# A change to a kernel

A Trainium2 kernel in raw Bass. Each change is traced through the code before it is run; then its result is given, and at the end why.

## The inputs

From the reference program:

~~~python
D_MODEL = 1024
BATCH = 1
SEQ = 1024
DEPTH = 1
DEC_BATCH = 8
DEC_SEQ = 16
PAST_LEN = 1024
CHUNK = 64
N_HEADS = 8
HEAD_DIM = 64
ATTN_W = N_HEADS * HEAD_DIM
N_IDX_HEADS = 8
IDX_DIM = 64
TOPK_MAX = 256
CONV_CH = 512
CONV_K = 31
FFN_HIDDEN = -(-8 * D_MODEL // (3 * 256)) * 256
NUM_BUCKETS = 32
MAX_DISTANCE = 128
Q_BLOCK = 128
EPS = 1e-6
NEG = -1e30
IN_SIZES = (ATTN_W, ATTN_W, ATTN_W, N_IDX_HEADS * IDX_DIM, IDX_DIM, N_IDX_HEADS, 2 * CONV_CH, D_MODEL, D_MODEL)
IN_COLS = 3 * ATTN_W + N_IDX_HEADS * IDX_DIM + IDX_DIM + N_IDX_HEADS + 2 * CONV_CH + 2 * D_MODEL
kernel_name = "hybrid_dsa_conformer_stream_step"
_drawn_inputs = setup_inputs
def setup_inputs(seed: int = 0) -> dict:
    key = jax.random.key(seed)
    ks = jax.random.split(key, 26)
    f32 = jnp.float32
    def nrm(k, shape, scale):
        return jax.random.normal(k, shape, f32) * scale
    def gain(k, shape):
        return 1.0 + 0.05 * jax.random.normal(k, shape, f32)
    return {
        "x_prompt": nrm(ks[0], (BATCH, SEQ, D_MODEL), 1.0),
        "x_sample": nrm(ks[1], (DEC_BATCH, DEC_SEQ, D_MODEL), 1.0),
        "cache_k": nrm(ks[2], (DEPTH, DEC_BATCH, PAST_LEN, N_HEADS, HEAD_DIM), 1.0),
        "cache_v": nrm(ks[3], (DEPTH, DEC_BATCH, PAST_LEN, N_HEADS, HEAD_DIM), 1.0),
        "cache_idx_k": nrm(ks[4], (DEPTH, DEC_BATCH, PAST_LEN, IDX_DIM), 1.0),
        "state_conv": nrm(ks[5], (DEPTH, DEC_BATCH, CONV_K - 1, CONV_CH), 0.5),
        "rel_bias": nrm(ks[6], (NUM_BUCKETS, N_HEADS), 0.5),
        "norm_mix_g": gain(ks[7], (DEPTH, D_MODEL)),
        "w_in": nrm(ks[8], (DEPTH, D_MODEL, IN_COLS), D_MODEL ** -0.5),
        "q_norm_g": gain(ks[9], (DEPTH, HEAD_DIM)),
        "k_norm_g": gain(ks[10], (DEPTH, HEAD_DIM)),
        "idx_k_norm_g": gain(ks[11], (DEPTH, IDX_DIM)),
        "conv_dw_w": nrm(ks[12], (DEPTH, CONV_K, 1, CONV_CH), CONV_K ** -0.5),
        "conv_dw_b": nrm(ks[13], (DEPTH, CONV_CH), 0.02),
        "conv_ln_g": gain(ks[14], (DEPTH, CONV_CH)),
        "conv_ln_b": nrm(ks[15], (DEPTH, CONV_CH), 0.02),
        "w_conv_out": nrm(ks[16], (DEPTH, CONV_CH, D_MODEL), CONV_CH ** -0.5),
        "w_attn_out": nrm(ks[17], (DEPTH, ATTN_W, D_MODEL), ATTN_W ** -0.5),
        "w_out": nrm(ks[18], (DEPTH, D_MODEL, D_MODEL), D_MODEL ** -0.5),
        "norm_ffn_g": gain(ks[19], (DEPTH, D_MODEL)),
        "w_ffn_gate": nrm(ks[20], (DEPTH, D_MODEL, FFN_HIDDEN), D_MODEL ** -0.5),
        "w_ffn_up": nrm(ks[21], (DEPTH, D_MODEL, FFN_HIDDEN), D_MODEL ** -0.5),
        "w_ffn_down": nrm(ks[22], (DEPTH, FFN_HIDDEN, D_MODEL), FFN_HIDDEN ** -0.5),
    }
def setup_inputs(seed=0):
    import zlib
    import numpy as np
    out = dict(_drawn_inputs(seed))
    spreads = {}
    factors = {'q_norm_g': 8.0, 'conv_dw_b': 4.082, 'conv_ln_g': 2.869, 'conv_ln_b': 7.909}
    for name, (base, spread) in spreads.items():
        noise = np.random.default_rng([zlib.crc32(name.encode()), seed]).standard_normal(out[name].shape)
        drawn = base * np.exp(spread * noise) if base else spread * noise
        out[name] = __import__('jax').numpy.asarray(drawn.astype(out[name].dtype))
    for name, factor in factors.items():
        out[name] = (out[name] * factor).astype(out[name].dtype)
    return out
~~~

## The kernel

This version passes the check below. Parts that the changes do not touch are left out, as marked.

~~~python
import math
from contextlib import ExitStack
import numpy as np
import concourse.bass as bass
from concourse import mybir
F32 = mybir.dt.float32
F32R = mybir.dt.float32r
I32 = mybir.dt.int32
U16 = mybir.dt.uint16
U8 = mybir.dt.uint8
ALU = mybir.AluOpType
ACT = mybir.ActivationFunctionType
AX = mybir.AxisListType
P = 128
D = 1024
NP = 1024
NS, QS = 8, 16
PAST = 1024
NTOK = NP + NS * QS
NT = NTOK // P
PB = NP // P
G = 384
NG = NTOK // G
H, HD = 8, 64
HP = H // 2
AW = H * HD
CH = 512
CT = CH // P
# ... lines 29 to 33 left out
TOPK = 256
# ... lines 35 to 38 left out
LS = PAST + NS * QS
# ... lines 40 to 45 left out
NSEL = PB - 1
UW = UP + NS * US
SLAB = 53184
CONVO = 17088
# ... lines 50 to 58 left out
class Chain:
    def __init__(self, eng, sem):
        self.eng, self.sem, self.n, self.base, self.i, self.per = eng, sem, 0, 0, None, 0
    def add(self, ins):
        ins.then_inc(self.sem, 1)
        self.n += 1
    def loop(self, i, per):
        self.base, self.n, self.i, self.per = self.base + self.n, 0, i, per
    def done(self, trips):
        assert self.n == self.per, (self.n, self.per)
# ... lines 69 to 72 left out
    def link(self, ins):
        self.add(ins)
        self.wait()
def build(nc, A, O):
    with ExitStack() as ctx:
# ... lines 78 to 83 left out
        def take(n, off=None):
            if off is None:
                off = at[0]
                at[0] += n
            return place(n, off, F32)
        def take_r(n, off):
            return place(n, off, F32R)
        def place(n, off, dtype):
            assert off + n <= SLAB
            bufs[0] += 1
            return nc.alloc_sbuf_tensor_at(f"buf{bufs[0]}", [P, n], dtype, offset=sbuf0 + 4 * off)[:]
# ... lines 95 to 98 left out
        o_gmix = at[0]
        gmix = take(D)
# ... lines 101 to 112 left out
        cw = small[:, 72:72 + CT * CK].rearrange("p (j k) -> p j k", j=CT)
# ... lines 114 to 135 left out
        scoreS = take(LS)
        uT = take(CT * UW).rearrange("p (j t) -> p j t", j=CT)
        o_w = at[0]
        iqT = take(HP * NTOK, o_q).rearrange("p (c t) -> p c t", c=HP)
        wiq = take(KD * IDXC, o_k).rearrange("p (k c) -> p k c", k=KD)
        xb = take(3 * D, o_w).rearrange("p (s d) -> p s d", s=3)
        hb = take(3 * D, o_w + 3 * D).rearrange("p (s d) -> p s d", s=3)
        o = o_w + 6 * D
        ikcT = take(4 * PAST, o_w + 8 * PAST).rearrange("p (s t) -> p s t", s=4)
# ... lines 145 to 147 left out
        rl = take(2 * LS, o_w + CONVO + NTOK).rearrange("p (s t) -> p s t", s=2)
        ikwN = take(NT * 72, o_w + 3 * LS).rearrange("p (t c) -> p t c", t=NT)
        ikn = take(NT * P, o_w + 3 * LS + NT * 72).rearrange("p (t c) -> p t c", t=NT)
        assert 3 * LS + NT * 72 + NT * P <= 6 * D
# ... lines 152 to 159 left out
        ikwT = take(NTOK, o)
        o += NTOK
        hits = [place(LS, o_gmix + LS // 4 * e, U8) for e in range(2)]
        hit = hits[0]
        upto = place(LS, o_gmix + LS // 4, U16)
        o = o_gmix + 3 * LS // 4
        thr = place(NSEL, o, I32)
# ... lines 167 to 173 stand in the diff
        wcol = take(4 * KD * P, o_k).rearrange("p (s k c) -> p s k c", s=4, k=KD)
        wcollo = take_r(4 * KD * P, o_k).rearrange("p (s k c) -> p s k c", s=4, k=KD)
        wcolhi = take_r(4 * KD * P, o_q).rearrange("p (s k c) -> p s k c", s=4, k=KD)
        gb = take(2 * NTOK, o_w + KD * NTOK).rearrange("p (s t) -> p s t", s=2)
        wqkv = [take(KD * AW, o_w + KD * NTOK + 2 * NTOK).rearrange("p (k c) -> p k c", k=KD),
                take(KD * AW, o_w).rearrange("p (k c) -> p k c", k=KD)]
        o = o_w + KD * AW
        hs = take(3 * D, o).rearrange("p (s k t) -> p s k t", s=3, k=KD)
        raw = take(3 * AW, o + 3 * D).rearrange("p (s c) -> p s c", s=3)
        qn = take(3 * AW, o + 3 * D + 3 * AW).rearrange("p (s c) -> p s c", s=3)
        sqc = take(2 * CT * G, o_w + 5 * HALF).rearrange("p (s j t) -> p s j t", s=2, j=CT)
        o = o_w + CONVO
        sigb = take(NTOK, o).rearrange("p (c t) -> p c t", c=NG)
        acc = take(NTOK, o)
        acc_pool = take(NTOK, o_w + (KD + 2) * NTOK + KD * AW)
        tap = take(NTOK, o + 2 * NTOK)
        acopy = take(NTOK, o + NTOK).rearrange("p (c t) -> p c t", c=NG)
# ... lines 191 to 196 stand in the diff
        std = scoreS
        onehot = take(RN, o_w + CONVO + NTOK)
        relb = take(H, o_w + CONVO + NTOK + RN)
        brow = take(RN, o_w + CONVO + NTOK + RN + H)
        bfar = take(1, o_w + CONVO + NTOK + 2 * RN + H)
        vN = take(NT * AW, o_h).rearrange("p (t c) -> p t c", t=NT)
        attnT = qT
        pT = take(4 * LS, o_h + NT * AW).rearrange("p (s t) -> p s t", s=4)
        ring = [o_w + HALF * e for e in (0, 1, 2, 3, 5, 6)]
        kcT = [take(HALF, o).rearrange("p (c t) -> p c t", c=HP) for o in ring]
        vc = [take(HALF, o).rearrange("p (k c) -> p k c", k=4) for o in ring]
        near = take(H * 2 * P, o_w + 4 * HALF).rearrange("p (h j) -> p h j", h=H)
        o = o_w + 6 * HALF
        maskS = [take(LS, o + 2 * D), take(LS, o_w + (KD + 2) * NTOK + KD * AW)]
        qbd = [take(P, b).rearrange("p (c m) -> p c m", c=HP) for b in (o_w + CONVO + D, o + 2 * D + LS)]
        nb = [take(2 * P, b) for b in (o_w + (KD + 3) * NTOK + KD * AW, o_w + CONVO + 2 * NTOK + D)]
        assert o + 2 * D + LS + P <= o_w + (KD + 2) * NTOK + KD * AW and D + P <= NTOK
        assert (KD + 3) * NTOK + KD * AW + 2 * P <= CONVO
        biasS = take(LS, o_w + CONVO + NTOK)
        lp = [take(NP, b) for b in (o_w + CONVO + 2 * NTOK, o_w + CONVO, o_g, o_gmix)]
        assert NP <= 2 * AW
# ... lines 218 to 221 left out
        o = o_w + 2 * KD * P + 4 * G
        wab = take(2 * KD * P, o).rearrange("p (s k c) -> p s k c", s=2, k=KD)
        gt = take(4 * NTOK, o + 2 * KD * P).rearrange("p (s g t) -> p s g t", s=2, g=2)
        part = take(2 * 2 * G, o_w + 2 * KD * P).rearrange("p (s g t) -> p s g t", s=2, g=2)
        attnhi = take_r(HP * NTOK, o_h).rearrange("p (c t) -> p c t", c=HP)
        attnlo = take_r(HP * NTOK, o_h + NT * AW).rearrange("p (c t) -> p c t", c=HP)
        chi = take_r(CT * NTOK, o_s).rearrange("p (j t) -> p j t", j=CT)
        clo = take_r(CT * UW, o_w - CT * UW).rearrange("p (j t) -> p j t", j=CT)[:, :, 0:NTOK]
        wabhi = take_r(2 * KD * P, o_w).rearrange("p (s k c) -> p s k c", s=2, k=KD)
        wablo = take_r(2 * KD * P, o).rearrange("p (s k c) -> p s k c", s=2, k=KD)
        wout = take(KD * D, o_w + 5 * LS + 2 * KD * P + 4 * NTOK).rearrange("p (k c) -> p k c", k=KD)
        hs2 = take(3 * D, o_w - 3 * D).rearrange("p (s k t) -> p s k t", s=3, k=KD)
        xs = take(3 * D, o_w + KD * NTOK).rearrange("p (s d) -> p s d", s=3)
        x1 = take(NT * D, o_h).rearrange("p (t d) -> p t d", t=NT)
        h2hi = take_r(KD * NTOK, o_w).rearrange("p (k t) -> p k t", k=KD)
        h2lo = take_r(KD * NTOK, o_q).rearrange("p (k t) -> p k t", k=KD)
        o = o_s
        wraw = take(2 * 2 * D, o).rearrange("p (s n) -> p s n", s=2)
        wguhi = take_r(2 * 2 * D, o + 4 * D).rearrange("p (s n) -> p s n", s=2)
        sg = take(2 * G, o + 8 * D).rearrange("p (s t) -> p s t", s=2)
        fhi = take_r(2 * G, o + 8 * D + 2 * G).rearrange("p (s t) -> p s t", s=2)
        flo = take_r(2 * G, o + 8 * D + 4 * G).rearrange("p (s t) -> p s t", s=2)
        assert o + 8 * D + 6 * G <= o_w
        o = o_w + KD * NTOK
        ys = take(3 * D, o).rearrange("p (s d) -> p s d", s=3)
        wgulo = take_r(2 * 2 * D, o + 3 * D).rearrange("p (s n) -> p s n", s=2)
        wdraw = take(2 * D, o + 7 * D).rearrange("p (s n) -> p s n", s=2)
        wdlo = take_r(2 * D, o + 7 * D).rearrange("p (s n) -> p s n", s=2)
        wdhi = take_r(2 * D, o + 9 * D).rearrange("p (s n) -> p s n", s=2)
        select = [(score[b], (b + 1) * P) for b in range(2, PB)] + [(scoreS, LS)]
        units = [(b, h) for b in range(PB) for h in range(H)]
        s = {}
        def S(name):
            if name not in s:
                s[name] = sem(name)
            return s[name]
# ... lines 258 to 261 left out
        NGLU, NCOL = 2 * CT, 2 * CT + 2 * KD
        POOL_TAPS = CK // 2
        N = len(units)
        before = {10: 0, 13: 1, 16: 2, 19: 3, 22: 4, 25: 5, 27: 6, 29: 7}
# ... lines 266 to 278 left out
        unit_step = [i for i, (kind, x) in enumerate(steps) for e in range(2 if kind == "prompt" else 1)]
# ... lines 280 to 288 left out
            logits_free.append(sum(2 if kind == "prompt" else 1 for kind, x in steps[:j + 1]))
        def step(i, kind):
            return steps[i][1] if 0 <= i < len(steps) and steps[i][0] == kind else None
        def first_unit(i):
            if not 0 <= i < len(steps):
                return None
            kind, x = steps[i]
            return ("prompt", 2 * x, unit_p[2 * x]) if kind == "prompt" else ("sample", x, unit_s[x])
# ... lines 297 to 302 stand in the diff
                sp.dma_start(dst, src).then_inc(S("const_in"), 16)
            sp.dma_start(ident, A["ident"]).then_inc(S("first_in"), 16)
            sp.dma_start(gmix, A["norm_mix_g"].partition_broadcast(P)).then_inc(S("first_in"), 16)
            for j in range(3):
                sp.dma_start(xb[:, j], A["x"][tok(j), :]).then_inc(S(f"x_in{j}"), 16)
            const(relb[0:NB], A["rel_bias"])
            const(onehot[0:NB], A["onehot"])
            const(wiq, A["w_iq"])
# ... lines 311 to 395 left out
            for h in range(H):
                r = slice(h * QS, (h + 1) * QS)
                sp.dma_start(biasS[r, PAST - P:PAST], skewed(h)[0:QS, 0:P]).then_inc(S("biasS_in"), 16)
                sp.dma_start(biasS[r, PAST:LS].rearrange("p (s q) -> p s q", s=NS),
# ... lines 400 to 415 left out
            def mask_in(st_):
                if st_ >= 2:
                    sp.wait_ge(S("biased"), unit_s[st_ - 2] + 1)
                sp.dma_start(maskS[st_ % 2], A["mask_scr"][st_ * QS:(st_ + 1) * QS].unsqueeze(0)
                             .to_broadcast([H, QS, LS])).then_inc(S(f"maskS_in{st_ % 2}"), 16)
# ... lines 421 to 460 left out
            def gu_in(ct, e):
                sp.dma_start(wraw[:, e], w_tile(ct)[:, 0:2 * D]).then_inc(S(f"wgu_in{e}"), 16)
# ... lines 463 to 477 left out
            def pair_in(g, i, first=False):
                for e in range(2):
# ... lines 480 to 485 left out
                    sp.dma_start(wdraw[:, e], w_tile(i * 2 + e)[:, 2 * D:3 * D]).then_inc(S(f"wd_in{e}"), 16)
# ... lines 487 to 507 left out
        def _(pe):
# ... lines 509 to 559 left out
            for b in range(2, PB):
                L = (b + 1) * P
# ... lines 562 to 628 left out
            def project(c, i, before):
                for j in range(3):
# ... lines 631 to 637 left out
                    if j == 0 and before is not None:
                        bc, bt = before
                        if bc < 2:
                            turn(bc, bt, 2, bc == 0 and isinstance(bt, int) and bt < 3)
# ... lines 642 to 655 left out
            def layer_sums(k, c):
                if k == 0:
                    pe.wait_ge(S("conv_made"), CT)
                    if c:
                        pe.wait_ge(S("d_made"), CT * c)
# ... lines 661 to 664 left out
                for j in range(CT):
                    l = mm(bank(5 + k, G), ones, cT[:, j, tok(c, G)] if k == 0 else sqc[:, c % 2, j],
                           start=j == 0, stop=j == CT - 1)
                l.then_inc(S("csum_done" if k == 0 else "sqsum_done"), 1)
            def rows(h):
                return slice(64 * (h % 2), 64 * (h % 2) + 64)
            def logits(i, p):
                b, c = divmod(p, HP)
                L = (b + 1) * P
                if i:
                    pe.wait_ge(S("biased"), logits_free[i])
                for o0 in range(0, L, 512):
                    w = min(512, L - o0)
                    for e in range(2):
                        l = mm(logit_banks(p, e)[:, o0:o0 + w], qT[rows(e), c, tok(b)], kT[rows(e), c, o0:o0 + w])
                        if o0 + w == L:
                            l.then_inc(S("qk_done"), 1)
            def logits_s(st_):
                pe.wait_ge(S("qbd_made"), 2 * (st_ + 1))
                pe.wait_ge(S("biased"), unit_s[st_])
                for n, (o0, w) in enumerate(((0, 512), (512, 512), (PAST, P))):
# ... lines 686 to 692 left out
            def turn_p(unit):
                kind, x, u = unit
                if u:
                    pe.wait_ge(S("pT_made"), u)
                if kind == "prompt":
                    pe.wait_ge(S("p_made"), x + 1)
                    for k in range(units[x][0] + 1):
                        l = nc.tensor.transpose(bank(4, w=2)[:, tok(k)], lp[x % 4][:, tok(k)], ident)
                else:
                    pe.wait_ge(S("exp_done"), u + 1)
                    for k in range(9):
                        if k == 8:
                            pe.wait_ge(S("attn_made"), attended_by[unit_step[u]])
                        l = nc.tensor.transpose(bank(4, w=2)[:, tok(k)] if k < 8 else bank(7, P), lpS[:, tok(k)], ident)
                l.then_inc(S("p_turned"), 1)
            def weighted(i, p):
# ... lines 709 to 712 left out
                if step(i - 2, "sample") is not None:
                    pe.wait_ge(S("pT_made"), unit_s[step(i - 2, "sample")] + 1)
# ... lines 715 to 733 left out
                               v[:, c * P:(c + 1) * P], start=k == 0, stop=k == 8)
                l.then_inc(S("pvS_done"), 1)
            def turn_out(st_):
                pe.wait_ge(S("oS_made"), st_ + 1)
                nc.tensor.transpose(bank(6, P), oS, ident).then_inc(S("oS_turned"), 1)
            for i in range(len(steps) + 6):
                if step(i, "prompt") is not None:
# ... lines 741 to 752 stand in the diff
                    turn_out(step(i - 4, "sample"))
                if 1 <= i <= NG:
                    layer_sums(0, i - 1)
                if 3 <= i < 3 + NG:
                    layer_sums(1, i - 3)
            def branches(i, first):
                for e in range(2):
# ... lines 760 to 801 left out
            def gate_up(g, ct, e):
                pe.wait_ge(S("wgu_split"), g * FT + ct + 1)
                for f, made, done in ((0, "silu_made", "g_done"), (1, "f_made", "u_done")):
                    if not (isinstance(ct, int) and ct == 0):
                        pe.wait_ge(S(made), g * FT + ct)
                    for k in range(KD):
                        c = slice((8 * f + k) * P, (8 * f + k + 1) * P)
# ... lines 809 to 811 left out
            def down(g, ct, e, first=False, last=False):
                pe.wait_ge(S("wd_split"), g * FT + ct + 1)
                pe.wait_ge(S("f_split"), g * FT + ct + 1)
                if first and not (isinstance(g, int) and g == 0):
                    pe.wait_ge(S("y_made"), g * 6)
                for tt in range(3):
                    for f in range(2):
                        c = slice(512 * f, 512 * f + 512)
# ... lines 820 to 822 left out
            def group(g):
                if isinstance(g, int):
# ... lines 825 to 844 left out
        def _(act):
            ac = nc.scalar.activation
            def x_squares(i, first=False):
                for j in range(3):
# ... lines 849 to 851 left out
                    ac(hb[:, j], xb[:, j], ACT.Square, accum_out=ss[:, j:j + 1]).then_inc(S("ss_made"), 1)
            def norm_group(i, last=False):
                for j in range(3):
                    act.wait_ge(S("h_turned"), i * 3 + j + 1)
                    for c in range(2):
                        ac(hT[:, 4 * c:4 * c + 4, tok(i * 3 + j)], bank(2 * j + c).rearrange("p (k t) -> p k t", k=4),
# ... lines 858 to 860 left out
                for c in range(HP + 1):
                    act.wait_ge(S("iq_done"), i * (HP + 1) + c + 1)
                    if c < HP:
                        l = ac(iqT[:, c, tok(i, G)], bank(6 + c % 2, G), ACT.Copy)
                    else:
                        l = ac(ikwT[0:72, tok(i, G)], bank(6 + c % 2, G)[0:72], ACT.Copy)
# ... lines 867 to 873 left out
            for c in range(2):
                ac(uT[:, :, UP:].rearrange("p j (s t) -> p j s t", s=NS)[:, :, 4 * c:4 * c + 4, 0:HIST],
                   bank(c).rearrange("p (j t) -> p j t", j=CT)[:, :, 0:120].rearrange("p j (s t) -> p j s t", s=4),
                   ACT.Copy).then_inc(S("state_made"), 1)
            act.wait_ge(S("ik_turned"), 1)
            ac(ikwN[:, 0:5], bank(2, 360).rearrange("p (t c) -> p t c", c=72), ACT.Copy).then_inc(S("ikwN_made"), 1)
            ac(ikwN[:, 5:9], bank(3, 288).rearrange("p (t c) -> p t c", c=72), ACT.Copy).then_inc(S("ikwN_made"), 1)
            act.wait_ge(S("ik_turned"), 2)
            for c in range(3):
                w = min(512, NTOK - 512 * c)
                ac(ikT[:, 512 * c:512 * c + w], bank(2 + c, w), ACT.Copy).then_inc(S("ikT_made"), 1)
            n = 0
            act.wait_ge(S("bias_out"), 16)
            for b in range(2, PB):
                for h in range(H):
# ... lines 889 to 891 left out
                    ac(rl[:, n % 2, 0:(b + 1) * P], bank(2 * (n % 4), w=2)[:, 0:(b + 1) * P], ACT.Relu)\
                        .then_inc(S("relu_done"), 1)
                    n += 1
            def col_high(i, m):
                act.wait_ge(S(f"wcol_in{m}"), i * 16 + 16)
                ac(wcolhi[:, m], wcol[:, m], ACT.Copy).then_inc(S("col_high"), 1)
# ... lines 898 to 901 left out
            for st_ in range(NS):
                act.wait_ge(S("logit_done"), n + st_ + 1)
                if st_ >= 2:
                    act.wait_ge(S("heads_summed"), st_ - 1)
                ac(rl[:, st_ % 2], bank(2, w=3, n=128), ACT.Relu).then_inc(S("relu_done"), 1)
                c = st_ - (NS - NG)
                if c >= 0:
# ... lines 909 to 914 stand in the diff
                if glu and t >= 2:
                    act.wait_ge(S("u_made"), 2 * (t // 2))
# ... lines 917 to 922 stand in the diff
                    else:
                        l = ac(gb[:, e, tok(c, G)], bank(3 * (1 - e) + c, G), ACT.Sigmoid)
                    l.then_inc(S("col_evac"), 1)
                if not glu:
                    act.wait_ge(S("col_evac"), (t + 1) * NG)
                    act.dma_start(A["gate_scr"][bass.ds(t - NGLU, 1)].rearrange("o p t -> p (o t)"), gb[:, e])\
                        .then_inc(S(f"gate_out{e}"), 16)
            for t in range(NGLU + 4):
                columns(t // 4, t % 4, t < NGLU)
                col_high((t + 3) // 4, (t + 3) % 4)
                if t == NGLU:
                    act.wait_ge(S("u_turned"), 1)
                    ac(uo, bank(6), ACT.Copy).then_inc(S("uo_made"), 1)
                    ac(ut[0:HIST], bank(7)[0:HIST], ACT.Copy).then_inc(S("uo_made"), 1)
# ... lines 937 to 944 left out
            def turned(c, t, j):
# ... lines 946 to 948 left out
                ac((kT if c == 0 else qT)[:, :, tok(t)], bank(3 + j).rearrange("p (c t) -> p c t", c=HP), ACT.Copy)\
                    .then_inc(S("turn_made"), 1)
            def evac(c, i, before):
                for j in range(3):
# ... lines 953 to 957 left out
                    if c < 2:
                        l = ac(raw[:, j], bank(j), ACT.Copy)
                    else:
                        l = ac(vN[:, bass.ds(i * 3 + j, 1)], bank(j).unsqueeze(1), ACT.Copy)
                    if c < 2:
                        l.then_inc(S("raw_made"), 1)
                        act.wait_ge(S("raw_made"), n + 1)
                        for h in range(H):
                            l = ac(bank(j)[:, h * HD:(h + 1) * HD], bank(j)[:, h * HD:(h + 1) * HD], ACT.Square,
                                   accum_out=ssq[:, j * H + h:j * H + h + 1])
# ... lines 968 to 981 left out
            def layer_norm(k, c):
                if k == 0:
                    act.wait_ge(S("d_made"), CT * (c + 1))
                    if c >= 2:
                        act.wait_ge(S("sqsum_done"), c - 1)
                    ac(sqc[:, c % 2], cT[:, :, tok(c, G)], ACT.Square).then_inc(S("sq_made"), 1)
                else:
                    act.wait_ge(S("mask_out"), 16)
                    act.wait_ge(S("sqsum_done"), c + 1)
                    ac(std[:, tok(c, G)], bank(6, G), ACT.Copy).then_inc(S("std_made"), 1)
                    if c == NG - 1:
                        act.wait_ge(S("std_made"), NG)
                        ac(std, std, ACT.Sqrt, scale=1.0 / CH, bias=epsc).then_inc(S("std_made"), 1)
            def swish(j):
                act.wait_ge(S("dn_made"), j + 1)
                ac(cT[:, j], cT[:, j], ACT.Silu, scale=lng[:, j:j + 1], bias=lnb[:, j:j + 1])\
                    .then_inc(S("c_made"), 1)
            def exps(unit):
# ... lines 1000 to 1005 left out
                ac(dst, dst, ACT.Exp, scale=-1.0, bias=nmx[:, e:e + 1], accum_out=sm[:, e:e + 1])\
                    .then_inc(S("exp_done"), 1)
            def turned_p(unit):
# ... lines 1009 to 1013 left out
                L = (units[x][0] + 1) * P if kind == "prompt" else PAST
                l = ac(pT[:, u % 4, 0:L], bank(4, w=2)[:, 0:L], ACT.Copy)
                if kind == "sample":
                    l = ac(pT[:, u % 4, PAST:LS], bank(7, P), ACT.Copy)
                l.then_inc(S("pT_made"), 1)
            def attended(p):
                b, c = divmod(p, HP)
                act.wait_ge(S("pv_done"), 2 * p + 2)
                ac(attnT[:, c, tok(b)], bank(7, P), ACT.Copy).then_inc(S("attn_made"), 1)
            def outputs(st_):
                act.wait_ge(S("oS_turned"), st_ + 1)
                for par in range(2):
# ... lines 1026 to 1028 left out
                    ac(attnT[r, :, t], o[:, :, QS * par:QS * par + QS], ACT.Copy).then_inc(S("attnS_made"), 1)
            for i in range(len(steps) + 6):
# ... lines 1031 to 1048 left out
                if i == len(steps):
                    act.wait_ge(S("biased"), turns)
                    act.wait_ge(S("p_turned"), unit_s[NS - 1] + 1)
                    act.wait_ge(S("c_made"), CT)
                    for c in range(NG):
                        ac(chi[:, :, tok(c, G)], cT[:, :, tok(c, G)], ACT.Copy).then_inc(S("merge_high"), 1)
            def wab_high(i, e, first=False):
# ... lines 1056 to 1058 left out
                ac(wabhi[:, e], wab[:, e], ACT.Copy).then_inc(S("merge_high"), 1)
# ... lines 1060 to 1065 left out
            for c in range(NG):
                ac(attnhi[:, :, tok(c, G)], attnT[:, :, tok(c, G)], ACT.Copy).then_inc(S("merge_high"), 1)
# ... lines 1068 to 1071 left out
            def turned_h2(t):
                act.wait_ge(S("h2_turned"), t + 1)
                for f in range(2):
                    ac(h2hi[:, 4 * f:4 * f + 4, tok(t)], bank(6 + f).rearrange("p (k t) -> p k t", k=4), ACT.Copy)\
                        .then_inc(S("h2T_made"), 1)
            def squares(i, first):
                for j in range(3):
# ... lines 1079 to 1082 left out
                    ac(xs[:, j], x1[:, bass.ds(t, 1)].rearrange("p o d -> p (o d)"), ACT.Square,
                       accum_out=ss[:, j:j + 1]).then_inc(S("ss_made"), 1)
            def gu_high(m, e):
                act.wait_ge(S(f"wgu_in{e}"), m * 16)
                ac(wguhi[:, e], wraw[:, e], ACT.Copy).then_inc(S("wgu_high"), 1)
# ... lines 1088 to 1091 left out
            def hidden(g, i, e, first=False):
# ... lines 1093 to 1097 left out
                ac(sg[:, e], bank(6, G), ACT.Silu).then_inc(S("silu_made"), 1)
                act.wait_ge(S("f_made"), u + 1)
                ac(fhi[:, e], sg[:, e], ACT.Copy).then_inc(S("f_high"), 1)
# ... lines 1101 to 1103 left out
                ac(wdhi[:, e], wdraw[:, e], ACT.Copy).then_inc(S("wd_high"), 1)
# ... lines 1105 to 1114 left out
        def _(dve):
            ve = nc.vector
            def low(lo, x, hi):
                return ve.tensor_tensor(lo, x, hi.bitcast(F32), ALU.subtract)
            ch = Chain(dve, S("dve_chain"))
            ch.add(ve.memset(ones, 1.0))
            ch.add(ve.memset(uT[:, :, 0:HIST], 0.0))
            ch.add(ve.memset(SW, 0.0))
            dve.wait_ge(S("first_in"), 16 * 2)
            def norm_group(i):
                for j in range(3):
                    dve.wait_ge(S("rstd_made"), i * 3 + j + 1)
                    ve.scalar_tensor_tensor(hb[:, j], xb[:, j], rstd[:, j:j + 1], gmix, ALU.mult, ALU.mult)\
# ... lines 1128 to 1130 left out
            ch.link(ve.tensor_copy(bfar[0:H], bank(7, 1)[0:H]))
            ve.tensor_scalar(brow[0:H], bank(7, RN)[0:H], bfar[0:H], None, ALU.subtract).then_inc(S("brow_made"), 1)
# ... lines 1133 to 1135 left out
            ve.tensor_scalar(iwN, ikwN[:, :, HD:72], ISC, None, ALU.mult).then_inc(S("iw_made"), 1)
            ch.link(ve.tensor_tensor(ikn[:, :, 0:HD], ikwN[:, :, 0:HD], ikwN[:, :, 0:HD], ALU.mult))
            ve.tensor_reduce(ssq[:, 0:NT], ikn[:, :, 0:HD], AX.X, ALU.add).then_inc(S("ssik_made"), 1)
            dve.wait_ge(S("rik_made"), 1)
            ch.link(ve.tensor_tensor(ikwN[:, :, 0:HD], ikwN[:, :, 0:HD],
                                     rsq[:, 0:NT].unsqueeze(2).to_broadcast([P, NT, HD]), ALU.mult))
            for c in range(2):
                ve.tensor_tensor(ikn[:, :, 64 * c:64 * c + 64], ikwN[:, :, 0:HD],
                                 ikg.unsqueeze(1).to_broadcast([P, NT, HD]), ALU.mult).then_inc(S("ikn_made"), 1)
            n = 0
            dve.wait_ge(S("iw_made"), 1)
            for b in range(2, PB):
                L = (b + 1) * P
                if b == 4:
                    dve.wait_ge(S("iws_in"), 16 * H)
                    ch.wait()
                    for st_ in range(NS):
                        ve.tensor_scalar(SW[:, st_, st_ * QS:(st_ + 1) * QS], delta, iwS[:, st_:st_ + 1], None, ALU.mult)\
                            .then_inc(S("sw_made"), 1)
                for h in range(H):
                    dve.wait_ge(S("relu_done"), n + 1)
                    w = iwN[:, b, h:h + 1]
                    if h == 0:
                        l = ve.tensor_scalar(score[b], rl[:, n % 2, 0:L], w, None, ALU.mult)
                    else:
                        dve.wait_ge(S("term_added"), n)
                        l = ve.scalar_tensor_tensor(score[b], rl[:, n % 2, 0:L], w, score[b], ALU.mult, ALU.add)
                    l.then_inc(S("term_added"), 1)
                    n += 1
            dve.wait_ge(S("hT_out"), 16 * NT)
# ... lines 1166 to 1189 stand in the diff
                    dve.wait_ge(S("mask_made"), n)
                ch.link(ve.tensor_scalar(hit[:, 0:L], sc, thrf[:, n:n + 1], None, ALU.is_equal))
                ch.link(ve.tensor_tensor_scan(upto[:, 0:L], hit[:, 0:L], hit[:, 0:L], 0.0, ALU.add, ALU.max))
                ch.link(ve.scalar_tensor_tensor(hit[:, 0:L], upto[:, 0:L], rest[:, n:n + 1], hit[:, 0:L],
                                                ALU.is_gt, ALU.mult))
                ch.link(ve.tensor_scalar(sc, sc, thrf[:, n:n + 1], NEG, ALU.is_lt, ALU.mult))
                ve.scalar_tensor_tensor(sc, hit[:, 0:L], NEG, sc, ALU.mult, ALU.add).then_inc(S("mask_made"), 1)
            dve.wait_ge(S("u_turned"), 1)
            dve.wait_ge(S("u_made"), 2 * CT)
            dve.wait_ge(S("out_state"), 48)
            ve.memset(biasS, 0.0).then_inc(S("biasS_zero"), 1)
            def conv_tap(j, d):
                outs = (acc[:, 0:NP], acc[:, NP:NTOK].rearrange("p (s q) -> p s q", s=NS))
                w = cw[:, j, d:d + 1]
                for x, out in ((uT[:, j, d:d + NP], outs[0]), (uSamp[:, j, :, d:d + QS], outs[1])):
                    if d == 0:
                        ch.add(ve.tensor_scalar(out, x, w, cb[:, j:j + 1], ALU.mult, ALU.add))
                    elif (j, d) == (CT - 1, POOL_TAPS):
                        ch.add(ve.tensor_scalar(out, x, w, None, ALU.mult))
                    else:
                        ch.add(ve.scalar_tensor_tensor(out, x, w, out, ALU.mult, ALU.add))
                ch.wait()
                if (j, d) == (CT - 1, CK - 1):
                    dve.wait_ge(S("conv_pool_made"), 1)
                    ve.tensor_tensor(cT[:, j], acc, acc_pool, ALU.add).then_inc(S("conv_made"), 1)
# ... lines 1215 to 1218 left out
            all_taps = [(j, d) for j in range(CT) for d in range(POOL_TAPS if j == CT - 1 else 0, CK)]
            for j, d in all_taps:
                conv_tap(j, d)
            def less_mean(c):
                dve.wait_ge(S("csum_done"), c + 1)
                for j in range(CT):
                    ve.scalar_tensor_tensor(cT[:, j, tok(c, G)], bank(5, G), -1.0 / CH, cT[:, j, tok(c, G)],
                                            ALU.mult, ALU.add).then_inc(S("d_made"), 1)
            def over_std(j):
                dve.wait_ge(S("std_made"), NG + 1)
                if j < NG:
                    ch.link(ve.reciprocal(std[:, tok(j, G)], std[:, tok(j, G)]))
                else:
                    ve.tensor_tensor(cT[:, j - NG], cT[:, j - NG], std, ALU.mult).then_inc(S("dn_made"), 1)
            def normalize(unit):
# ... lines 1234 to 1236 left out
                ch.link(ve.reciprocal(rc[:, e:e + 1], sm[:, e:e + 1]))
                ve.tensor_scalar(p, p, rc[:, e:e + 1], None, ALU.mult).then_inc(S("p_made"), 1)
            def bias_max(dst, src, add, e, start):
                return ve.tensor_tensor_reduce(dst, src, add, -1.0, start, ALU.add, ALU.min, nmx[:, e:e + 1])
            def diagonal(st_):
                q = qbd[st_ % 2]
                if st_ < 2:
                    ch.link(ve.memset(q, 0.0))
                else:
                    dve.wait_ge(S("qk_done"), unit_s[st_ - 2] + 1)
                for par in range(2):
                    r = slice(64 * par, 64 * par + 64)
                    t = slice(NP + st_ * QS, NP + (st_ + 1) * QS)
                    ve.tensor_copy(q[r, :, QS * par:QS * par + QS], qT[r, :, t]).then_inc(S("qbd_made"), 1)
            def biased(unit):
                kind, n, u = unit
                dve.wait_ge(S("qk_done"), u + 1)
                if kind == "sample":
                    if n:
                        dve.wait_ge(S("p_turned"), unit_s[n - 1] + 1)
                    else:
                        dve.wait_ge(S("dn_made"), CT)
                    dve.wait_ge(S("maskS_made"), n + 1)
                    bias_max(lpS, bank(0, w=3, n=P), maskS[n % 2], 8 + n % 2, 3e38).then_inc(S("biased"), 1)
                    return
                b = units[n][0]
                e, L = n % 4, (b + 1) * P
                far = max(L - 2 * P, 0)
# ... lines 1265 to 1267 left out
                start = 3e38
                if far:
                    ch.link(bias_max(lp[e][:, 0:far], src[:, 0:far], score[b][:, 0:far], 4 + e, 3e38))
                    start = nmx[:, 4 + e:5 + e]
                dve.wait_ge(S("nb_made"), n + 1)
                bias_max(lp[e][:, far:L], src[:, far:L], nb[n % 2][:, 2 * P - (L - far):2 * P], e, start)\
                    .then_inc(S("biased"), 1)
            def scaled(st_):
# ... lines 1276 to 1278 left out
                ch.link(ve.reciprocal(rc[:, e:e + 1], sm[:, e:e + 1]))
                if st_:
                    dve.wait_ge(S("oS_turned"), st_)
                ve.tensor_scalar(oS, bank(6, P), rc[:, e:e + 1], None, ALU.mult).then_inc(S("oS_made"), 1)
# ... lines 1283 to 1318 left out
            def gated(i, first=False, last=False):
                for e in range(2):
# ... lines 1321 to 1324 left out
                    for c in range(NG):
# ... lines 1326 to 1334 left out
                        ve.tensor_tensor(mergedT[:, bass.ds(i * 2 + e, 1), tok(c, G)], part[:, q, 0:1],
                                         part[:, q, 1:2], ALU.add).then_inc(S("merged"), 1)
# ... lines 1337 to 1341 left out
            def normed(t, j):
                dve.wait_ge(S("rstd_made"), NT + t + 1)
                ve.scalar_tensor_tensor(xs[:, j], x1[:, bass.ds(t, 1)].rearrange("p o d -> p (o d)"),
                                        rstd[:, j:j + 1], gmix, ALU.mult, ALU.mult).then_inc(S("h2_made"), 1)
# ... lines 1346 to 1353 left out
            def residual(i, first, last=False):
                for j in range(3):
# ... lines 1356 to 1362 left out
                    for f in range(2):
                        r = slice(512 * f, 512 * f + 512)
                        ve.tensor_tensor(x1[:, bass.ds(t, 1), r], bank(2 * j + f).unsqueeze(1),
                                         xs[:, j:j + 1, r], ALU.add).then_inc(S("x1_made"), 1)
# ... lines 1367 to 1371 left out
            def hidden_tile(g, i, e, first=False):
# ... lines 1373 to 1376 left out
                ve.tensor_tensor(sg[:, e], sg[:, e], bank(7, G), ALU.mult).then_inc(S("f_made"), 1)
# ... lines 1378 to 1383 left out
            def hidden(g, first):
# ... lines 1385 to 1391 left out
                for tt in range(3):
                    if not first:
                        dve.wait_ge(S(f"y_out{tt}"), g * 16)
                    for f in range(2):
                        r = slice(512 * f, 512 * f + 512)
                        ve.tensor_tensor(ys[:, tt:tt + 1, r], bank(2 * tt + f).unsqueeze(1),
                                         x1[:, bass.ds(g * 3 + tt, 1), r], ALU.add).then_inc(S("y_made"), 1)
# ... lines 1399 to 1402 left out
        def _(pool):
# ... lines 1404 to 1428 left out
            for b in range(2, PB):
                L = (b + 1) * P
                pool.wait_ge(S("term_added"), H * (b - 1))
                gp.memset(score[b][0:CHUNK, L - CHUNK:L], NEG).then_inc(S("score_done"), 1)
# ... lines 1433 to 1440 left out
            gp.tensor_tensor(scoreS[:, PAST:LS], scoreS[:, PAST:LS], newneg, ALU.add).then_inc(S("score_done"), 1)
# ... lines 1442 to 1462 left out
            for t in range(NCOL - 3):
                col_low(t + 3)
                if t < NGLU and t % 2:
# ... lines 1466 to 1468 left out
                    gp.tensor_tensor(uT[:, j, HIST:UP], a[:, 0:NP], b[:, 0:NP], ALU.mult).then_inc(S("u_made"), 1)
                    gp.tensor_tensor(uSamp[:, j, :, HIST:US], a[:, NP:NTOK].rearrange("p (s q) -> p s q", s=NS),
                                     b[:, NP:NTOK].rearrange("p (s q) -> p s q", s=NS), ALU.mult)\
                        .then_inc(S("u_made"), 1)
                if t == NGLU - 1:
                    pool.wait_ge(S("u_made"), 2 * CT)
# ... lines 1475 to 1485 left out
            def qk_norm(c, i, first):
                for j in range(3):
                    n = c * NT + i * 3 + j
                    pool.wait_ge(S("qkv_evac"), n + 1)
                    if c < 2:
# ... lines 1491 to 1502 left out
                        gp.tensor_tensor(qn[:, j], raw[:, j], kg if c == 0 else qg, ALU.mult).then_inc(S("qn_made"), 1)
# ... lines 1504 to 1515 left out
            for i in range(len(steps)):
# ... lines 1517 to 1528 left out
                if step(i + 2, "sample") is not None:
                    st_ = step(i + 2, "sample")
                    pool.wait_ge(S(f"maskS_in{st_ % 2}"), 16 * (st_ // 2 + 1))
                    gp.tensor_tensor(maskS[st_ % 2], maskS[st_ % 2], biasS, ALU.add).then_inc(S("maskS_made"), 1)
# ... lines 1533 to 1603 left out
~~~

## The check

Each version is built for the chip and then run in the instruction-level simulator with its race detector on. The run must end, and the outputs must be finite and agree with the reference within bounds. A version can fail by a data race, a semaphore race, a deadlock, NaN or inf, wrong values, a read of memory that it has not written, or a refusal by the build. The simulator fills memory that was never written with NaN and refuses most reads of bytes that still belong to an earlier tile. The race detector takes semaphore waits and drains, with what follows from them, as order. Queue order serves between TensorE's matmuls and transposes, except in the row-tile case below; on another engine it does not order a compute instruction's write after an earlier compute instruction's read, whatever the distance. It also counts as data races, when nothing orders them, two engines on one PSUM bank and 32-partition quadrant, reads included; two matmuls from different row tiles of one tiling mode into one bank and quadrant; and two Pool instructions in which different Q7 cores both read or both write the same 16 partitions, the cores being counted from each operand's start partition. A wait on an engine's compute instruction covers its earlier compute instructions. Most reads of SBUF or PSUM bytes last written under another tensor's name are refused, padding included.

## Change 1, to the kernel above

~~~diff
--- before.py
+++ after.py
@@ -167,7 +167,11 @@
         flip = place(NSEL, o + 8, I32)
         cnt = take(NSEL, o + 16)
         rest = take(NSEL, o + 24)
-        assert NSEL <= 8 and o + 32 <= o_gmix + D
+        kvec = take(2, o + 32)
+        diff = take(2, o + 34)
+        least = take(2, o + 36)
+        assert NSEL <= 8 and o + 38 <= o_gmix + D
+        signs = place(LS, o_gmix + LS // 2, U8)
         thrf = thr.bitcast(F32)
         hhi = take_r(KD * NTOK, o_w).rearrange("p (k t) -> p k t", k=KD)
         hlo = take_r(KD * NTOK, o_h).rearrange("p (k t) -> p k t", k=KD)
@@ -191,6 +195,7 @@
         us = take(CT * P, o + NTOK).rearrange("p (j t) -> p j t", j=CT)
         uo = take(CH, o + NTOK + CH)
         ut = take(CH, o + NTOK + 2 * CH)
+        raised = take(LS, o_w + CONVO)
         uSamp = uT[:, :, UP:].rearrange("p j (s t) -> p j s t", s=NS)
         cT = uT[:, :, 0:NTOK]
         NLOG = (PB - 2) * H
@@ -297,6 +302,8 @@
         def second_unit(i):
             p = step(i, "prompt")
             return None if p is None else ("prompt", 2 * p + 1, unit_p[2 * p + 1])
+        NSIGN = 2
+        signed = list(enumerate(select))[NSEL - NSIGN:]
         @block.sync
         def _(sp):
             def const(dst, src):
@@ -741,12 +748,12 @@
                     logits(i, step(i, "prompt"))
                 if step(i, "sample") is not None:
                     logits_s(step(i, "sample"))
+                if second_unit(i - 2):
+                    turn_p(second_unit(i - 2))
                 if step(i - 3, "prompt") is not None:
                     weighted(i, step(i - 3, "prompt"))
                 if step(i - 3, "sample") is not None:
                     weighted_s(step(i - 3, "sample"))
-                if second_unit(i - 2):
-                    turn_p(second_unit(i - 2))
                 if first_unit(i - 1):
                     turn_p(first_unit(i - 1))
                 if step(i - 4, "sample") is not None:
@@ -909,6 +916,16 @@
                     ac(hhi[:, :, tok(c, G)], hT[:, :, tok(c, G)], ACT.Copy).then_inc(S("h_high"), 1)
             act.wait_ge(S("heads_summed"), NS)
             ac(scoreS, bank(5, w=3, n=P), ACT.Copy).then_inc(S("scoreS_copied"), 1)
+            def sign_step(g):
+                step = g - g // 9
+                if g % 9 == 8 or step >= 32:
+                    return
+                act.wait_ge(S("thr_made"), step + 1)
+                for j, (n, (sc, L)) in enumerate(signed):
+                    if step or j:
+                        act.wait_ge(S("signs_made"), NSIGN * step + j)
+                    ac(signs[:, 0:L], sc, ACT.Sign, scale=-1.0, bias=thrf[:, n:n + 1], accum_out=cnt[:, n:n + 1])\
+                        .then_inc(S("signs_made"), 1)
             def columns(i, m, glu):
                 t = i * 4 + m
                 e = m % 2
@@ -917,6 +934,8 @@
                 if not glu and not (isinstance(t, int) and t < NGLU + 2):
                     act.wait_ge(S(f"gate_out{e}"), (i * 2 + m // 2 - NGLU // 2) * 16)
                 for c in range(NG):
+                    if isinstance(t, int):
+                        sign_step(t * NG + c)
                     act.wait_ge(S("col_done"), t * NG + c + 1)
                     if glu:
                         l = ac((acopy if e else sigb)[:, c], bank(3 * (1 - e) + c, G), ACT.Copy if e else ACT.Sigmoid)
@@ -1166,24 +1185,45 @@
             for c in range(NG):
                 dve.wait_ge(S("h_high"), c + 1)
                 low(hlo[:, :, tok(c, G)], hT[:, :, tok(c, G)], hhi[:, :, tok(c, G)]).then_inc(S("h_split"), 1)
-            def count(op):
-                for n, (sc, L) in enumerate(select):
-                    if n >= 2:
+            def count(op, tiles):
+                for j, (n, (sc, L)) in enumerate(tiles):
+                    if j >= 2:
                         ch.wait(1)
-                    ch.add(ve.tensor_scalar(hits[n % 2][:, 0:L], sc, thrf[:, n:n + 1], None, op, ALU.add,
+                    ch.add(ve.tensor_scalar(hits[j % 2][:, 0:L], sc, thrf[:, n:n + 1], None, op, ALU.add,
                                             accum_out=cnt[:, n:n + 1]))
                 ch.wait()
+            tiles = list(enumerate(select))
+            own, other = slice(0, NSEL - NSIGN), slice(NSEL - NSIGN, NSEL)
+            for j, (n, (sc, L)) in enumerate(signed):
+                ch.add(ve.memset(kvec[:, j:j + 1], float(L - 2 * TOPK)))
             dve.wait_ge(S("score_done"), NSEL)
-            ch.link(ve.memset(thr, 0))
+            ve.memset(thr, 0).then_inc(S("thr_made"), 1)
+            dve.wait_ge(S("thr_made"), 1)
             for bit in range(31, -1, -1):
-                count(ALU.is_ge)
-                ch.link(ve.tensor_scalar(flip, cnt, float(TOPK), -1.0 if bit == 31 else float(1 << bit),
-                                         ALU.is_lt, ALU.mult))
+                count(ALU.is_ge, tiles[own])
+                value = -1.0 if bit == 31 else float(1 << bit)
+                ch.add(ve.tensor_scalar(flip[:, own], cnt[:, own], float(TOPK), value, ALU.is_lt, ALU.mult))
+                dve.wait_ge(S("signs_made"), NSIGN * (32 - bit))
+                ch.link(ve.tensor_tensor(diff, cnt[:, other], kvec, ALU.subtract))
+                ch.link(ve.tensor_scalar(flip[:, other], diff, 0.0, value, ALU.is_gt, ALU.mult))
                 if bit:
-                    ch.link(ve.scalar_tensor_tensor(thr, thr, 1 << (bit - 1), flip, ALU.bitwise_xor, ALU.bitwise_xor))
+                    ve.scalar_tensor_tensor(thr, thr, 1 << (bit - 1), flip, ALU.bitwise_xor, ALU.bitwise_xor)\
+                        .then_inc(S("thr_made"), 1)
+                    dve.wait_ge(S("thr_made"), 33 - bit)
                 else:
                     ch.link(ve.tensor_tensor(thr, thr, flip, ALU.bitwise_xor))
-            count(ALU.is_gt)
+            count(ALU.is_gt, tiles)
+            dve.wait_ge(S("u_made"), 2 * CT)
+            for j, (n, (sc, L)) in enumerate(signed):
+                ch.link(ve.tensor_scalar(raised[:, 0:L], sc, thrf[:, n:n + 1], 3e38, ALU.is_le, ALU.mult))
+                ch.link(ve.tensor_tensor_reduce(raised[:, 0:L], raised[:, 0:L], sc, 1.0, 3e38, ALU.add, ALU.min,
+                                                least[:, j:j + 1]))
+            ch.link(ve.tensor_scalar(diff, cnt[:, other], float(TOPK), None, ALU.is_ge))
+            ch.link(ve.tensor_tensor(least, least, diff, ALU.mult))
+            ch.link(ve.tensor_scalar(diff, diff, 1.0, 3e38, ALU.subtract, ALU.mult))
+            ch.link(ve.tensor_tensor(least, least, diff, ALU.add))
+            ch.link(ve.tensor_tensor(thrf[:, other], thrf[:, other], least, ALU.max))
+            count(ALU.is_gt, tiles[other])
             ch.link(ve.tensor_scalar(rest, cnt, -1.0, float(TOPK), ALU.mult, ALU.add))
             for n, (sc, L) in enumerate(select):
                 if n:
~~~

### Trace

1. The hunks in order:
   - Layout hunk: adds `kvec`, `diff`, `least` (2 words each, at `o + 32`, `o + 34`, `o + 36`) and `signs` (U8) in the gmix area.
   - `raised = take(LS, o_w + CONVO)`, in the area of `sigb` and `acc`.
   - `NSIGN = 2`, `signed` = the last two select tiles.
   - TensorE: `turn_p(second_unit(i - 2))` moves ahead of `weighted` and `weighted_s`.
   - ScalarE: `sign_step`, called in `columns` for int t. It uses `thr_made`, `signs_made`, `signs`, `cnt`.
   - VectorE: `count(op, tiles)` on a subset, the split `flip`, the repair with `raised`/`least`, and a wait on `u_made`.

2. Space and overlap. LS = 1152, so `hits` take words 0..288 and 288..576 of gmix. `signs` takes 576..864, and `upto` takes 288..864. `o` = 864, so thr 864, flip 872, cnt 880, rest 888, kvec 896, diff 898, least 900..902. 902 ≤ 1024. Of these, only `upto` meets `signs`. `upto` is written after VectorE has passed `signs_made` ≥ 64, which is all the signs there are. Closed.

3. Indices. NSEL = 7 and `select` has b = 2..7 plus scoreS. `signed` is n = 5 (L = 1024) and n = 6 (L = 1152), `own` is 0:5, `other` is 5:7. kvec = 512 and 640. Both halves of `flip` are written before the full xor reads it.

4. Do 32 steps fit in ScalarE's static trips? NGLU = 8, so t = 0..11 and NG = 3, giving g = 0..35. g = 0..7 gives steps 0..7, and 8 is skipped. g = 9..16 gives 8..15, g = 18..25 gives 16..23, g = 27..34 gives 24..31. g = 35 is skipped, and g = 36 would give step 32, which returns. Each step runs exactly once.

5. Semaphore values. The memset makes `thr_made` 1. Bit 31 (step 0): ScalarE waits for 1 and adds two signs; VectorE waits `signs_made` ≥ 2, xors, and waits `thr_made` ≥ 2 = 33 - 31. Bit 16 (step 15): ScalarE waits for 16, VectorE waits for 32 signs and then `thr_made` ≥ 17. Bit 0 (step 31): ScalarE waits for 32, reached after bit 1; VectorE waits for 64. Each sign after the first waits for `NSIGN * step + j`, exactly the earlier ones, so writes of `signs` are ordered.

6. Races on `thr` and `cnt`. ScalarE reads thr only after `thr_made`; VectorE rewrites thr after `signs_made`. `cnt[:, other]` is read in the linked `diff` before `thr_made` rises, so ScalarE's next accumulation is ordered. The `ch.add` on `flip[:, own]` is covered by the wait in the following `ch.link`. The first `signs` write follows VectorE's gmix reads, because `thr_made` covers them. The kvec memsets follow `h_high`, which follows the transposes of every hb tile, so the earlier gmix reads are done. The scores ScalarE reads follow `score_done` through VectorE. The masks written into `sc` later follow all signs.

7. Deadlock in the search? ScalarE blocks in `columns` for VectorE. VectorE needs `h_high` and `scoreS_copied`, both earlier on ScalarE, and `score_done`, issued on Pool before its column loop. Inside the bits VectorE needs only signs. The new `u_made` ≥ 8 wait comes after all 32 steps, hence with ScalarE in t = 11. Pool's products need columns t ≤ 7, already evacuated. No printed line closes a circle.

8. Is Sign legal with a U8 output? The values are -1, 0, 1, and -1 does not fit U8, but nothing reads `signs`. The Trainium skill's activation-table page says the accumulator adds the fp32 results, so the narrow store does not enter `cnt`. Sums up to 1152 are exact. The bias is a `[P, 1]` fp32 operand, which is allowed. The affine step is one fused fp32 multiply-add, so distinct scores of ordinary size near thr do not give zero.

9. Is the predicate right? The sum is lt - gt = 2·lt + eq - L. Exceeding L - 512 means 2·lt + eq > 2(L - 256). With eq = 0 this is ge < 256. Above the true T: lt > L - K, so it flips correctly. Below T: lt + eq ≤ L - K, so it stays. Only at T may it flip wrongly: with one element at T, lt = L - K and 2·lt + 1 exceeds the bound. The search then ends just below T.

10. Does the repair restore T? If the search ended below T, `count(ALU.is_gt, tiles)` is at least 256 and `diff` = 1. `raised` is 3e38 + sc where sc ≤ thr and sc elsewhere, and its minimum is T. `least * 1 + 0` = T, and max gives T. Otherwise `diff` = 0 and least becomes -3e38, so thr stays. 3e38 - 1e30 and -3e38 are finite. `other` is counted again before `rest`, and `own` keeps its counts. At least 960 scores per row are above -1e30, so thr stays far from inf and NaN codes. After the sign flip the xor gives 0xBFFFFFFF, a finite number. A T of exactly zero would meet the two signed zeros, but the 256th of about 1000 scores with mixed head weights is well above zero in ordinary rows.

11. `raised` covers o_w + CONVO .. + 1152, exactly `sigb`. Its last reader is Pool's product for t = 7, covered by `u_made` ≥ 8; later columns write `gb`. `us`, `uo` and `ut` begin at + NTOK, so the uo transfer is untouched. `raised[:, 0:L]` is written before its in-place read, both linked. `acc` is later written at d = 0 before it is read. Closed.

12. `tensor_tensor_reduce` follows the shape of `bias_max`: scale 1.0, start 3e38, add, min. All operands are SBUF fp32 on full partitions, so start quadrants agree. `hits[j % 2]` reuse with `ch.wait(1)` holds: at j = 2 only the j = 1 instruction may be open.

13. TensorE reorder: banks. `turn_p` for prompt writes banks 4-5; the printed evacuations put weighted output in bank 7 and weighted_s in bank 6. The bank's earlier reader is covered by `pT_made` ≥ u. The wait in `weighted` on step(i - 2) being a sample cannot coincide with a second unit of i - 2.

14. Reorder: pT slots. The second unit u of step i - 2 needs ScalarE's copy of u - 1. Units u - 2 and u - 3 are at most those of step i - 3, so u - 4 and u - 5 lie in step i - 4 or older, weighted at iteration i - 1 or earlier. Slots are free even if the copy relied on `p_turned` covering earlier products. The order among turns and among weighted calls is unchanged.

15. Reorder: a cycle? It would come, for instance, if ScalarE or VectorE put `attended` or `scaled` of step i - 3 ahead of the exp or normalize of the second unit of i - 2, or ahead of the copy of u - 1. Those loop bodies (1031 to 1048, 1283 to 1318) are left out, so this stays an open risk; no printed line shows it.

16. Weighing. No certain fault was found. The riskiest new access is `raised` over `sigb`, closed by `dve.wait_ge(S("u_made"), 2 * CT)`; next is ScalarE's `cnt` accumulation, closed by the `thr_made`/`signs_made` exchange. The residual risk is the unseen order behind the moved turn. The forecast is a pass.

Verdict before the run: it passes the check (chance of passing: 82 in 100).

### Result

The version was refused by the build.

~~~text
AssertionError: SBUF tensor buf44_92 offset=21128 not aligned to 32
  line 1636, in kernel: build(nc, A, O)
  line 171, in build: diff = take(2, o + 34)
  line 88, in take: return place(n, off, F32)
  line 94, in place: return nc.alloc_sbuf_tensor_at(f"buf{bufs[0]}", [P, n], dtype, offset=sbuf0 + 4 * off)[:]
~~~

## Trying a fix

The build asks that every SBUF tensor that `place` makes start at a byte offset that is a multiple of 32, and it refused `diff = take(2, o + 34)` at offset 21128. The helper `place` forms `sbuf0 + 4 * off`, so a legal start moves in units of 8 words. 21128 is 660 * 32 + 8, hence `kvec` at `o + 32` starts two words earlier at 21120, which is a multiple of 32, and `o` itself is aligned. Change 1 packed its two-word arrays two words apart. `least` at `o + 36` would start at 21136 and be refused next. The older neighbours `thr`, `flip`, `cnt` and `rest` all stand 8 words apart. `signs` at `LS // 2` = 576 words keeps the alignment, and `raised` shares the start of `sigb`. A repair can put `diff` and `least` on 8-word steps and raise the space bound; the gmix area has room, so nothing else needs to move.

~~~diff
--- before.py
+++ after.py
@@ -169,7 +169,7 @@
         rest = take(NSEL, o + 24)
         kvec = take(2, o + 32)
-        diff = take(2, o + 34)
-        least = take(2, o + 36)
-        assert NSEL <= 8 and o + 38 <= o_gmix + D
+        diff = take(2, o + 40)
+        least = take(2, o + 48)
+        assert NSEL <= 8 and o + 56 <= o_gmix + D
         signs = place(LS, o_gmix + LS // 2, U8)
         thrf = thr.bitcast(F32)
~~~

`diff` now starts at byte 21152 and `least` at 21184, both multiples of 32. Relative to `o_gmix` the block ends at 864 + 56 = 920 words, below 1024, and meets neither `upto` nor `signs`, so the ordering argument for the gmix area is unchanged. The build stopped before any instruction ran, so a later fault may still be hidden: the moved `turn_p` among left-out waits, or the `Sign` output into U8. Those weigh more than the new offsets. Chance of passing: 82 in 100.

The patched version passed the check.

The run confirms that the build accepts the three small buffers and that change 1 as a whole, with its moved `turn_p`, its signs and its repair of `thr`, passes the check; the patched version was not run on a chip. No run tested those hunks alone. The patch cures the fault for the check and gives up only unused words of the gmix area. Slicing all three arrays from one buffer at `o + 32` would meet the rule too, since only the buffer's own start is placed; that version was not run.

## Why change 1 failed

The rule that decides the case is the builder's own: an SBUF buffer that `place` puts at an explicit offset must start on a 32-byte boundary. `place` counts 4-byte words, so the start has to be a whole number of 8-word steps from an aligned base. Before the change these lines were protected by spacing buffers of `NSEL` = 7 words eight words apart.

On a chip. The build refuses this version, so no program exists and nothing reaches a chip.

The trace in hindsight. Step 2 is the one that failed. It set down "kvec 896, diff 898, least 900..902", compared 902 with 1024, looked for overlaps and wrote "Closed". It assumed that any word offset is a legal start and never tested alignment.

The printed code gave the hint: 7-word buffers step by 8, beside `assert NSEL <= 8`. The element-size rule of the Trainium skill's SBUF page is met by the refused placement, `o + 34`, and by `o + 36`, which the build did not reach; the builder's own rule is stricter.

Step 16's "No certain fault was found" and its ranking of `raised` over `sigb` fall with step 2. Step 12 checked the new reduce for its form, dtype and start quadrant, not whether `least` could be placed. The trip count of step 4 and the semaphore counts of step 5 recount correctly. Step 15 left the moved turn open; the patched version keeps that order and passed.

To carry over. When a change to this kernel packs small buffers at explicit word offsets through `take` or `place`, check that each start is a multiple of 8 words (32 bytes) from an aligned base, as well as checking overlap and the end bound. A spacing wider than the buffers need, such as 8 words for 7, is a sign of such a rule.
